# A change to a kernel

A Trainium2 kernel in Tile. Each change is traced through the code before it is run; then its result is given, and at the end why.

## The inputs

From the reference program:

~~~python
D_MODEL = 2048
BATCH = 1
SEQ = 256
DEPTH = 1
MLA_HEADS = 8
MLA_NOPE = 128
MLA_ROPE = 64
MLA_QK = MLA_NOPE + MLA_ROPE
MLA_V = 128
Q_LORA = 512
KV_LORA = 256
ROPE_THETA = 10000.0
Q_BLOCK = 128
ML_HEADS = 8
ML_DQK = 128
ML_DV = 128
ML_CONV = 4
ML_CHUNK = 64
F_BIAS_LO = 3.0
F_BIAS_HI = 6.0
MLA_W = MLA_HEADS * MLA_V
ML_W = ML_HEADS * ML_DV
N_GROUPS = 4
EXP_PER_GROUP = 8
N_EXPERTS = N_GROUPS * EXP_PER_GROUP
TOP_K = 2
D_FF_EXPERT = 512
EPS = 1e-6
IN_SIZES = (Q_LORA, KV_LORA, MLA_ROPE, 2 * ML_HEADS * ML_DQK, ML_HEADS * ML_DV, ML_W, ML_HEADS, ML_HEADS, D_MODEL, D_MODEL)
IN_COLS = Q_LORA + KV_LORA + MLA_ROPE + 2 * ML_HEADS * ML_DQK + ML_HEADS * ML_DV + ML_W + 2 * ML_HEADS + 2 * D_MODEL
kernel_name = "hybrid_mla_mlstm_hmoe_adaln"
~~~

The reference program's inputs, by name, type and shape:

~~~text
x: float32 [1, 256, 2048]
c: float32 [1, 2048]
positions: int32 [1, 256]
w_ada: float32 [1, 2048, 12288]
b_ada: float32 [1, 12288]
norm_mix_g: float32 [1, 2048]
w_in: float32 [1, 2048, 9040]
q_a_norm_g: float32 [1, 512]
w_uq: float32 [1, 512, 1536]
kv_a_norm_g: float32 [1, 256]
w_ukv: float32 [1, 256, 2048]
q_norm_g: float32 [1, 192]
k_norm_g: float32 [1, 192]
conv_w: float32 [1, 4, 2048]
conv_b: float32 [1, 2048]
b_mlstm_gates: float32 [1, 2, 8]
mlstm_norm_g: float32 [1, 1024]
w_proj_a: float32 [1, 1024, 2048]
w_proj_b: float32 [1, 1024, 2048]
w_out: float32 [1, 2048, 2048]
norm_ffn_g: float32 [1, 2048]
w_group: float32 [1, 2048, 4]
b_group: float32 [1, 4]
w_router: float32 [1, 2048, 32]
b_router: float32 [1, 32]
w_gate_e: float32 [1, 32, 2048, 512]
w_up_e: float32 [1, 32, 2048, 512]
w_down_e: float32 [1, 32, 512, 2048]
~~~

## The kernel

This version passes the check below. Parts that the changes do not touch are left out, as marked.

~~~python
from contextlib import ExitStack
import numpy as np
import concourse.bass as bass
import concourse.tile as tile
from concourse import mybir
from concourse._compat import with_exitstack
F32 = mybir.dt.float32
F32R = mybir.dt.float32r
I32 = mybir.dt.int32
U32 = mybir.dt.uint32
AF = mybir.ActivationFunctionType
ALU = mybir.AluOpType
AX = mybir.AxisListType
PSUM = bass.MemoryType.PSUM
P = 128
T = 256
D = 2048
KT = D // P
H = 8
EPS = 1e-6
NE = 32
NEG = -1.0e30
HEAD_QK = 4
A2_BUFS = 38
TURN = [4, 9]
B2 = 12
AHEAD = 6
ADA_NUM, ADA_DEN = 3, 7
GATE_AHEAD = 4
HEAD_N = 7 + HEAD_QK
def _slots(*spec):
    out, n = {}, 0
    for name, w in spec:
        out[name] = slice(n, n + w)
        n += w
    return out, n
COLS, NCOLS = _slots(("b_ada", 96), ("mix_g", 16), ("qa_g", 4), ("kva_g", 2), ("qn_g", 1), ("qr_g", 1), ("kn_g", 1),
                     ("kr_g", 1), ("conv_w", 64), ("conv_b", 16), ("ml_g", 8), ("ffn_g", 16), ("gate_b", 16),
                     ("route_b", 36), ("inv", 1), ("cond", 16))
CONST, NCONST = _slots(("ident", 128), ("ones", 128), ("ustrict", 128), ("iota1", 128), ("giota", 32), ("eiota", 32),
                       ("ltmask", 32), ("static", 32), ("ecol", 1), ("scol", 1))
MASKS, NMASKS = _slots(("causal", 128), ("mask_st", 384), ("upper", 256), ("rot", 128), ("dup", 128), ("sel8", 64))
DENSE = 0
HEAVY = [("dense", 0), ("dense", 1), ("dense", 2), ("stack", 3, 1), ("stack", 4, 1), ("stack", 5, 1), ("stack", 6, 1)]
LIGHT = [("stack", 15, 4), ("stack", 19, 4), ("stack", 23, 4), ("stack", 27, 4), ("stack", 7, 2), ("stack", 9, 2),
         ("stack", 11, 2), ("stack", 13, 2)]
@with_exitstack
def decoder_layer_kernel(ctx, tc, xT, c, pos, cols_d, const_d, mask_d, w_ada, w_head, w_half, w_blk, w_mlv, w_pa, w_pb, w_out,
                         w_uq, w_ukv, w_rt, w_gu, w_dn, outT, probe=lambda *a: None):
    nc = tc.nc
    act, vec, pe, pool = nc.scalar, nc.vector, nc.tensor, nc.gpsimd
    ctx.enter_context(tc.manual_schedule(engines={mybir.EngineType.SP}))
    keep = ctx.enter_context(tc.tile_pool(name="keep", bufs=1))
    psum = ctx.enter_context(tc.tile_pool(name="psum", bufs=8, space=PSUM))
    big = ctx.enter_context(tc.tile_pool(name="big", bufs=9))
    w4 = ctx.enter_context(tc.tile_pool(name="w4", bufs=3))
    def bank(name):
        return psum.tile([P, 512], F32, name=name, tag="bank")
    def u8(name, dt=F32):
        return big.tile([P, 2048], dt, name=name, tag="u8")
    def flat(x):
        return x.rearrange("p a t -> p (a t)")
    def by2(x):
        return x.rearrange("p (a t) -> p a t", t=T)
    xs = keep.tile([P, KT, T], F32, name="xs")
    cols = keep.tile([P, NCOLS], F32, name="cols")
    const = keep.tile([P, NCONST], F32, name="const")
    mod = keep.tile([P, 96], F32, name="mod")
    gs = keep.tile([P, 2, KT], F32, name="gs")
    bada1 = keep.tile([P, 96], F32, name="bada1")
    epsc = keep.tile([P, 1], F32, name="epsc")
    rstd2 = keep.tile([P, T], F32, name="rstd2")
    rtok = keep.tile([P, 2], F32, name="rtok")
    lgc = keep.tile([P, 36], F32, name="lgc")
    lg = keep.tile([P, 2, 40], F32, name="lg")
    def col(name, i=0, n=1, p0=0, p1=P):
        s = COLS[name].start + i
        return cols[p0:p1, s:s + n]
    def con(name, a=0, b=None, p1=P):
        s = CONST[name]
        return const[:p1, s.start + a:(s.stop if b is None else s.start + b)]
    ident, ones = con("ident"), con("ones")
    cond = u8("cond")
    nc.sync.dma_start(cond, c.to_broadcast([P, D]))
    nc.scalar.dma_start(cols, cols_d)
    nc.scalar.dma_start(const, const_d)
    act.activation(cond, cond, AF.Silu)
    for i in range(2):
        nc.sync.dma_start(xs[:, 8 * i:8 * i + 8], xT[:, 8 * i:8 * i + 8])
    vec.memset(epsc, EPS)
    pool.memset(lg, NEG)
    vec.tensor_scalar(bada1, col("b_ada", 0, 96), 1.0, None, op0=ALU.add)
    def ada(i):
        raw = u8("raw")
        nc.sync.dma_start(raw, w_ada[i])
        vec.scalar_tensor_tensor(raw, raw, 1.0, cond, op0=ALU.mult, op1=ALU.mult, accum_out=mod[:, i:i + 1])
    def ada_bias(a, b):
        vec.tensor_tensor(mod[:, a:b], mod[:, a:b], col("b_ada", a, b - a), op=ALU.add)
    def ada_gain(which, k0, k1, base, g):
        s = slice(base + k0, base + k1)
        if k1 - k0 == 1:
            vec.tensor_scalar(gs[:, which, k0:k1], mod[:, s], bada1[:, s], col(g, k0), op0=ALU.add, op1=ALU.mult)
        else:
            vec.tensor_tensor(gs[:, which, k0:k1], mod[:, s], bada1[:, s], op=ALU.add)
            vec.tensor_tensor(gs[:, which, k0:k1], gs[:, which, k0:k1], col(g, k0, k1 - k0), op=ALU.mult)
    def rsqrt(out, ssum, n):
        act.activation(out, ssum, AF.Ln, bias=epsc, scale=1.0 / n)
        act.activation(out, out, AF.Exp, scale=-0.5)
    phase_a = ExitStack()
    a1 = phase_a.enter_context(tc.tile_pool(name="a1", bufs=1))
    a2 = phase_a.enter_context(tc.tile_pool(name="a2", bufs=A2_BUFS))
    masks = a1.tile([P, NMASKS], F32, name="masks")
    nc.scalar.dma_start(masks, mask_d)
    def msk(name, a=0, b=None, p1=P):
        s = MASKS[name]
        return masks[:p1, s.start + a:(s.stop if b is None else s.start + b)]
    def t2(name, dt=F32):
        return a2.tile([P, 512], dt, name=name, tag="t2")
    def pair(name, dt=F32):
        return by2(t2(name, dt))
    def split(raw):
        n = raw.shape[-1]
        hi = w4.tile([P, 1024], F32R, name="whi", tag="whi")[:, :n]
        lo = w4.tile([P, 1024], F32R, name="wlo", tag="wlo")[:, :n]
        act.activation(hi, raw, AF.Copy)
        vec.tensor_tensor(lo, raw, hi.bitcast(F32), op=ALU.subtract)
        return hi, lo
    def split_act(src, name):
        hi, lo = pair(name + "h", F32R), pair(name + "l", F32R)
        act.activation(hi, src, AF.Copy)
        vec.tensor_tensor(lo, src, hi.bitcast(F32), op=ALU.subtract)
        return hi, lo
    def mm3(out, wh, wl, xh, xl, first, last):
        pe.matmul(out, wh, xh, start=first, stop=False)
        pe.matmul(out, wh, xl, start=False, stop=False)
        pe.matmul(out, wl, xh, start=False, stop=last)
    ssum = bank("ssum")
    acc = t2("acc")
    for i in range(8):
        sq = t2("sq") if i else acc
        act.activation(by2(sq), xs[:, 2 * i:2 * i + 2], AF.Square)
        if i:
            pool.tensor_tensor(acc, acc, sq, op=ALU.add)
    for j in range(2):
        pe.matmul(ssum[:, :T], ones, acc[:, j * T:(j + 1) * T], start=j == 0, stop=j == 1)
    rstd = t2("rstd")
    rsqrt(rstd[:, :T], ssum[:, :T], D)
    hh = [u8("hh", F32R).rearrange("p (k t) -> p k t", t=T) for _ in range(2)]
    hl = [u8("hl", F32R).rearrange("p (k t) -> p k t", t=T) for _ in range(2)]
    def hhk(k):
        return hh[k // 8][:, k % 8]
    def hlk(k):
        return hl[k // 8][:, k % 8]
    rest_ada = list(range(32, 48)) + list(range(64, 80)) + list(range(48, 64)) + list(range(80, 96))
    ada_done = {47: lambda: ada_bias(32, 48), 79: lambda: ada_gain(1, 0, KT, 64, "ffn_g"),
                63: lambda: ada_bias(48, 64), 95: lambda: ada_bias(80, 96)}
    side, pend = [], []
    ticks, headless = [0], [False]
    def step():
        while side:
            try:
                next(side[0])
                return
            except StopIteration:
                side.pop(0)
    def tick():
        ticks[0] += 1
        step()
        if headless[0] and rest_ada and (ticks[0] * ADA_NUM) // ADA_DEN > ((ticks[0] - 1) * ADA_NUM) // ADA_DEN:
            i = rest_ada.pop(0)
            ada(i)
            ada_done.get(i, lambda: None)()
    def emit():
        w, fn, after = pend.pop(0)
        fn(*w)
        if after:
            after()
        tick()
    def push(raw, fn, after=None):
        pend.append((split(raw), fn, after))
        if len(pend) > 1:
            emit()
    def flush():
        while pend:
            emit()
    def load(src):
        raw = u8("raw")
        nc.sync.dma_start(raw, src)
        return raw
    def push_block(raw, out, kt, xh, xl, after=None):
        for h in range(kt // 8):
            def fn(wh, wl, h=h):
                for k in range(8):
                    n = h * 8 + k
                    s = slice(k * P, (k + 1) * P)
                    mm3(out, wh[:, s], wl[:, s], xh(n), xl(n), n == 0, n == kt - 1)
            push(raw[:, h * 1024:(h + 1) * 1024], fn, after if h == kt // 8 - 1 else None)
    def evac(src, name, gain=None):
        t = t2(name)
        if gain:
            act.activation(t, src, AF.Identity, scale=col(gain))
        else:
            act.activation(t, src, AF.Copy)
        return by2(t)
    def square(src):
        t = t2("sq")
        act.activation(t, src, AF.Square)
        return by2(t)
# ... lines 209 to 211 left out
    def half_pair(src, half, after):
        raw = load(src[half])
        b = bank("hp")
        for i in range(2):
            push_block(raw[:, i * 1024:(i + 1) * 1024], b[:, i * T:(i + 1) * T], 8, lambda k: hhk(k + 8 * half),
                       lambda k: hlk(k + 8 * half), (lambda: after(b)) if i else None)
# ... lines 218 to 222 left out
                def fn(wh, wl, n0=g * 4 + q * 2):
                    for j in range(2):
                        n = n0 + j
                        k = n + 8 * half
                        ns = slice(j * 512, j * 512 + 512)
                        for tt in range(2):
                            ts = slice(tt * P, (tt + 1) * P)
                            pe.matmul(vb[tt], hhk(k)[:, ts], wh[:, ns], start=n == 0, stop=False)
                            pe.matmul(vb[tt], hlk(k)[:, ts], wh[:, ns], start=False, stop=False)
                            pe.matmul(vb[tt], hhk(k)[:, ts], wl[:, ns], start=False, stop=n == 7)
                push(raw[:, q * 1024:(q + 1) * 1024], fn, (lambda: after(vb)) if g == 1 and q == 1 else None)
            yield
    def keep_part(*keys):
        def after(bs):
            for key, b in zip(keys, bs if isinstance(bs, list) else [bs]):
                part[key] = t2("part")
                act.activation(part[key], b, AF.Copy)
        return after
    def add_part(*keys, then=None):
        def after(bs):
            for key, b in zip(keys, bs if isinstance(bs, list) else [bs]):
                vec.tensor_tensor(part[key], b, part[key], op=ALU.add)
            if then:
                then()
        return after
    def first_halves():
        for i in range(6):
            half_pair(w_half[i], 0, keep_part(("qk", i)))
            yield
        for nh in range(2):
            yield from v_half(nh, 0, keep_part(("v", nh, 0), ("v", nh, 1)))
        for i in range(4):
            half_pair(w_half[6 + i], 0, keep_part(("o", i)))
            yield
    trig = t2("trig")
    cs, sn = trig[:, :T], trig[:, T:]
    def rope_tables():
        pi = a2.tile([P, T], I32, name="pi", tag="t2")
# ... lines 261 to 276 left out
    def conv(i, src):
        if qk[i // 2] is None:
            qk[i // 2] = pair("qk")
        t = qk[i // 2]
        y = t[:, i % 2]
        act.activation(y, src, AF.Identity, bias=col("conv_b", i), scale=col("conv_w", 48 + i))
        for s in (1, 2, 3):
            vec.scalar_tensor_tensor(y[:, s:], src[:, :T - s], col("conv_w", 16 * (3 - s) + i), y[:, s:],
                                     op0=ALU.mult, op1=ALU.add)
        if i % 2:
            act.activation(t, t, AF.Silu)
    def head_out():
        cq.extend(evac(hb[i], "cq") for i in range(2))
        ckv.append(evac(hb[2], "ckv"))
        nar.append(t2("nar"))
        act.activation(nar[0][:, :T], hblk[6], AF.Copy)
        sqc.extend(square(hb[i]) for i in range(3))
        yield
        for i in range(HEAD_QK):
            conv(i, hblk[7 + i])
            yield
        tc.keep_in_program_order(act.activation(trig, trig, AF.Sin))
    def after_head():
        headless[0] = True
        side.extend([head_out(), lora_norm(), k_rope()])
    rope_tables()
    def conv_pair(i):
        for j in range(2):
            conv(HEAD_QK + 2 * i + j, part["qk", i][:, j * T:(j + 1) * T])
            yield
# ... lines 307 to 326 left out
    def rope(src, n):
        w = n * T
        rp = bank("rp")
        pe.matmul(rp[:, :w], msk("rot"), flat(src)[:, :w], start=True, stop=True)
        a, b = pair("ra"), pair("rb")
        for dst, s0, tr in ((a, src, cs), (b, by2(rp), sn)):
            vec.tensor_tensor(dst[:, :n], s0[:, :n], tr[:, None, :].to_broadcast([P, n, T]), op=ALU.mult)
        vec.tensor_tensor(a[:, :n], a[:, :n], b[:, :n], op=ALU.add)
        return a
    stat = {}
    SC = 192.0 ** -0.5
    def sel(h):
        return con("ident", h, h + 1, p1=8).to_broadcast([8, P])
    def head_stat(which, pr, sq, extra):
        for h in range(2):
            p0 = 64 * h
# ... lines 343 to 352 left out
    def q_rope(i):
        yield
        qr[i] = rope(qr[i], 2)
        yield
# ... lines 357 to 361 left out
                def fn(wh, wl, b=b):
                    for j in range(2):
                        for k in range(4):
                            s = slice(j * 512 + k * P, j * 512 + (k + 1) * P)
                            xh, xl = cn[k // 2]
                            mm3(b[:, j * T:(j + 1) * T], wh[:, s], wl[:, s], xh[:, k % 2], xl[:, k % 2], k == 0, k == 3)
                def after(b=b, ch=ch, half=half):
                    s = square(b)
                    if ch == 2:
                        qr[half], sqr[half] = evac(b, "qr", "qr_g"), s
                        side.append(q_rope(half))
                    else:
                        pr = 2 * ch + half
                        qn[pr] = evac(b, "qn", "qn_g")
                        side.append(head_stat("q", pr, s, sqr[pr // 2][:, pr % 2]))
                push(raw[:, half * 1024:(half + 1) * 1024], fn, after)
    def k_rope():
        kb = bank("kb")
        pe.matmul(kb[:, :T], msk("dup", p1=64), nar[0][0:64, :T], start=True, stop=True)
        kd = t2("kd")
        vec.tensor_scalar(kd[:, :T], kb[:, :T], col("kr_g"), None, op0=ALU.mult)
        act.activation(kd[:, T:], kb[:, :T], AF.Square)
        kro.append(None)
        kro.append(kd[:, T:])
        yield
        kro[0] = rope(by2(kd), 1)[:, 0]
        yield
    rq = a1.tile([P, 2, 8], F32, name="rq")
    def qk_scale():
        rows = []
        for which in "qk":
            r = a2.tile([8, T], F32, name="rrow", tag="t2")
# ... lines 394 to 398 left out
        for tt in range(2):
# ... lines 400 to 417 left out
            def fn(wh, wl, bs=bs):
                for i in range(4):
                    for k in range(2):
                        s = slice(i * 256 + k * P, i * 256 + (k + 1) * P)
                        mm3(bs[i // 2][:, (i % 2) * T:(i % 2 + 1) * T], wh[:, s], wl[:, s], xh[:, k], xl[:, k], k == 0, k == 1)
            def after(bs=bs, half=half):
                for i in range(2):
                    s = square(bs[i])
                    kn[2 * half + i] = evac(bs[i], "kn", "kn_g")
                    side.append(head_stat("k", 2 * half + i, s, kro[1]))
# ... lines 428 to 431 left out
            def fn(wh, wl, vb=vb):
                for k in range(2):
                    ns = slice(k * 512, k * 512 + 512)
                    for tt in range(2):
                        ts = slice(tt * P, (tt + 1) * P)
                        pe.matmul(vb[tt], xh[:, k, ts], wh[:, ns], start=k == 0, stop=False)
                        pe.matmul(vb[tt], xl[:, k, ts], wh[:, ns], start=False, stop=False)
                        pe.matmul(vb[tt], xh[:, k, ts], wl[:, ns], start=False, stop=k == 1)
            def after(vb=vb):
                row = []
                for tt in range(2):
                    v = t2("vv")
                    act.activation(v, vb[tt], AF.Copy)
                    row.append(v)
                vv.append(row)
            push(raw[:, nh * 1024:(nh + 1) * 1024], fn, after)
    def vslice(v, st, h):
        return v[h // 4][st][:, (h % 4) * P:(h % 4 + 1) * P]
    oT = [None] * 4
    def score(out, h, ts, ns):
        pr = h // 2
        pe.matmul(out, qn[pr][:, h % 2, ts], kn[pr][:, h % 2, ns], start=True, stop=False)
        pe.matmul(out, qr[pr // 2][:, pr % 2, ts], kr[pr][:, h % 2, ns], start=False, stop=True)
    def softmax(s, h0, nh, w, tt):
        sv = s.rearrange("p (h w) -> p h w", w=w)
        mx = a1.tile([P, 8], F32, name="mx", bufs=4)
        vec.tensor_reduce(mx[:, :nh], sv, axis=AX.X, op=ALU.max)
        vec.scalar_tensor_tensor(mx[:, :nh], mx[:, :nh], -1.0, rq[:, tt, h0:h0 + nh], op0=ALU.mult, op1=ALU.mult)
        for h in range(nh):
            act.activation(sv[:, h], sv[:, h], AF.Exp, bias=mx[:, h:h + 1], scale=rq[:, tt, h0 + h:h0 + h + 1],
                           accum_out=mx[:, 4 + h:5 + h])
        vec.reciprocal(mx[:, 4:4 + nh], mx[:, 4:4 + nh])
        vec.tensor_tensor(sv, sv, mx[:, 4:4 + nh, None].to_broadcast([P, nh, w]), op=ALU.mult)
        return sv
# ... lines 466 to 508 left out
    def ml_v():
        for nh in range(2):
            def then(nh=nh):
                mlv[nh] = [part["v", nh, 0], part["v", nh, 1]]
            for _ in v_half(nh, 1, add_part(("v", nh, 0), ("v", nh, 1), then=then)):
                pass
    ml = {}
    def ml_gates():
        li = a1.tile([P, 2, 8], F32, name="li")
        lf = a1.tile([P, 6, 16], F32, name="lf")
        gb = bank("gb")
        for tt in range(2):
# ... lines 521 to 530 left out
        act.activation(e, e, AF.Exp, scale=-1.0)
        vec.tensor_scalar(u, e, 1.0, None, op0=ALU.add)
# ... lines 533 to 535 left out
        vec.tensor_tensor(d, d, u, op=ALU.mult)
        vec.tensor_tensor(l, l, d, op=ALU.subtract)
        vec.tensor_scalar(f, f, 0.0, None, op0=ALU.min)
        vec.tensor_tensor(nlf, l, f, op=ALU.subtract)
# ... lines 540 to 551 left out
        cb = bank("cb")
# ... lines 553 to 555 left out
        acol = a1.tile([P, 2, 8], F32, name="acol")
        vec.tensor_tensor(acol, cb[:, 0:16].rearrange("p (a h) -> p a h", h=8), li, op=ALU.add)
        sc = [a2.tile([8, 384], F32, name=f"sc{i}", tag="t2") for i in range(2)]
# ... lines 559 to 565 left out
        m = a2.tile([8, 384], F32, name="mrow", tag="t2")
        vec.tensor_copy(m[:, 0:T], sc[i][:, P:])
        vec.tensor_copy(m[:, T:], sc[i][:, T:384])
        em = a2.tile([8, T], F32, name="em", tag="t2")
# ... lines 570 to 578 left out
    def ml_heads():
# ... lines 580 to 606 left out
        dn = a2.tile([8, T], F32, name="dn", tag="t2")
# ... lines 608 to 631 left out
    def pick(lst, i):
        return lambda k: lst[k // 2][i][:, k % 2]
    def pair_gemm(srcs, name, after):
        b = bank(name)
        for i in range(2):
            push_block(load(srcs[i]), b[:, i * T:(i + 1) * T], KT, hhk, hlk, (lambda: after(b)) if i else None)
    def proj_gemm(src, x, after):
        raw = load(src)
        b = bank("pjb")
        for i in range(2):
            push_block(raw[:, i * 1024:(i + 1) * 1024], b[:, i * T:(i + 1) * T], 8, pick(x, 0), pick(x, 1),
                       (lambda: after(b)) if i else None)
    firsts, n_first = first_halves(), 0
    for k in range(KT):
        ada(16 + k)
        ada(k)
# ... lines 648 to 651 left out
        hp = t2("hp")
        vec.scalar_tensor_tensor(hp[:, :T], xs[:, k], gs[:, 0, k:k + 1], rstd[:, :T], op0=ALU.mult, op1=ALU.mult)
        act.activation(hhk(k), hp[:, :T], AF.Identity, bias=mod[:, k:k + 1])
        vec.scalar_tensor_tensor(hlk(k), hp[:, :T], mod[:, k:k + 1], hhk(k).bitcast(F32), op0=ALU.add, op1=ALU.subtract)
        for j0, j1 in ((0, 6), (6, HEAD_N)):
            def fn(wh, wl, j0=j0, j1=j1, k=k):
                for j in range(j0, j1):
                    s = slice((j - j0) * P, (j - j0 + 1) * P)
                    mm3(hblk[j], wh[:, s], wl[:, s], hhk(k), hlk(k), k == 0 and j % 2 == 0,
                        k == KT - 1 and (j % 2 == 1 or j == HEAD_N - 1))
            push(raw[:, j0 * P:j1 * P], fn, after_head if k == KT - 1 and j1 == HEAD_N else None)
        while n_first < 14 * (k - 7) // 8:
            next(firsts)
            n_first += 1
    for _ in firsts:
        pass
    for i in range(6):
        half_pair(w_half[i], 1, add_part(("qk", i), then=lambda i=i: side.append(conv_pair(i))))
        if i == 3:
            q_gemm()
    kv_gemm()
    ml_v()
    side += [qk_scale(), attend(), ml_gates()]
    def gate_out(pr):
        def then():
            so[pr] = part["o", pr]
            act.activation(so[pr], so[pr], AF.Sigmoid)
        return add_part(("o", pr), then=then)
    for pr in range(4):
        half_pair(w_half[6 + pr], 1, gate_out(pr))
    flush()
    side.append(ml_heads())
    mixed, gated, mxs = [None] * 8, [None] * 8, [None] * 8
    def gate(i):
        store, pr = (mixed, i) if i < 8 else (gated, i - 8)
        def after(b):
            store[pr] = t2("mx")
            act.activation(store[pr], b, AF.Sigmoid)
        pair_gemm([w_blk[2 * i + j] for j in range(2)], "ga", after)
    def proj(i):
        pr = i % 8
        src, w = (oT, w_pa) if i < 8 else (hm, w_pb)
        def after(b):
            t = mixed[pr] if i < 8 else gated[pr]
            vec.tensor_tensor(t, b, t, op=ALU.mult)
            if i >= 8:
                vec.tensor_tensor(t, t, mixed[pr], op=ALU.add)
                mxs[pr] = split_act(by2(t), "mx")
        if pr == 0:
            while src[3] is None:
                step()
        proj_gemm(w[pr], src, after)
    for i in range(16 + GATE_AHEAD):
        if i < 16:
            gate(i)
        if i >= GATE_AHEAD:
            proj(i - GATE_AHEAD)
    probe("qn", *qn); probe("qr", *qr); probe("kn", *kn); probe("kr", *kr)
    probe("oTh", *[o[0] for o in oT]); probe("oTl", *[o[1] for o in oT])
    probe("qk", *qk)
    wr = a1.tile([P, KT * 36], F32, name="wr")
    nc.scalar.dma_start(wr, w_rt)
    accs = t2("accs")
    lb = bank("lb")
    last = {}
    ahead = []
    def prefetch():
        n = len(ahead)
        ahead.append(load(w_gu[DENSE, n] if n < 8 else w_dn[DENSE, n - 8]))
    for n in range(KT):
        b = bank("wo")
        def after(b=b, n=n):
            vec.scalar_tensor_tensor(xs[:, n], b[:, :T], mod[:, 32 + n:33 + n], xs[:, n], op0=ALU.mult, op1=ALU.add)
            sq = t2("sq") if n else accs
            act.activation(sq[:, :T], xs[:, n], AF.Square)
            if 0 < n < KT - 1:
                pool.tensor_tensor(accs[:, :T], accs[:, :T], sq[:, :T], op=ALU.add)
            xg = sq[:, T:]
            vec.tensor_scalar(xg, xs[:, n], gs[:, 1, n:n + 1], None, op0=ALU.mult)
            w = wr[:, n * 36:(n + 1) * 36]
            pe.matmul(lb[:, 64:100], mod[:, 48 + n:49 + n].to_broadcast([P, P]), w, start=n == 0, stop=False)
            for tt in range(2):
                ts = slice(tt * P, (tt + 1) * P)
                pe.matmul(lb[:, 128 + 64 * tt:164 + 64 * tt], xg[:, ts], w, start=False, stop=False)
                pe.matmul(lb[:, tt:tt + 1], sq[:, ts], ones[:, 0:1], start=False, stop=n == KT - 1 and tt == 1)
            last[0] = sq
        push_block(load(w_out[n]), b[:, :T], KT, pick(mxs, 0), pick(mxs, 1), after)
        if n >= KT - 6:
            prefetch()
    while len(ahead) < AHEAD:
        prefetch()
    flush()
    while rest_ada:
        tick()
    sb2 = bank("ss2")
    pe.matmul(sb2[:, :T], ones, accs[:, :T], start=True, stop=False)
    pe.matmul(sb2[:, :T], ones, last[0][:, :T], start=False, stop=True)
    rsqrt(rstd2, sb2[:, :T], D)
    rsqrt(rtok, lb[:, 0:2], D)
    vec.tensor_tensor(lgc, lb[:, 64:100], col("route_b", 0, 36), op=ALU.add)
    for tt in range(2):
        for dst, c0, c1 in ((0, 0, 4), (8, 4, 36)):
            o = 128 + 64 * tt
            vec.scalar_tensor_tensor(lg[:, tt, dst:dst + c1 - c0], lb[:, o + c0:o + c1], rtok[:, tt:tt + 1], lgc[:, c0:c1],
                                     op0=ALU.mult, op1=ALU.add)
    probe("hmh", *[o[0] for o in hm]); probe("hml", *[o[1] for o in hm])
    probe("mxh", *[o[0] for o in mxs]); probe("mxl", *[o[1] for o in mxs])
    probe("mod", mod); probe("x1", xs)
    phase_a.close()
    mo = ctx.enter_context(tc.tile_pool(name="mo", bufs=1, reuse_waits="tile"))
    big2 = ctx.enter_context(tc.tile_pool(name="big2", bufs=7, reuse_waits="tile"))
    b2 = ctx.enter_context(tc.tile_pool(name="b2", bufs=B2, reuse_waits="tile"))
    def s2(name, dt=F32):
        return b2.tile([P, 512], dt, name=name, tag="t2b")
    def v8(name, dt=F32):
        return big2.tile([P, 2048], dt, name=name, tag="u8b")
    turn = [0, 1, 9]
    def fetch(src):
        turn[0] += 1
        raw = v8("rawb") if (turn[0] * turn[1]) // turn[2] > ((turn[0] - 1) * turn[1]) // turn[2] else u8("raw")
        nc.sync.dma_start(raw, src)
        return raw
    def load_gu(e, ch):
        if isinstance(e, int):
            return ahead[ch] if ch < len(ahead) else fetch(w_gu[e, ch])
        return fetch(w_gu[bass.ds(e, 1), ch].rearrange("a p k -> p (a k)"))
    def load_dn(e, ch):
        if isinstance(e, int):
            return ahead[ch + 8] if ch + 8 < len(ahead) else fetch(w_dn[e, ch])
        return fetch(w_dn[bass.ds(e, 1), ch].rearrange("a p k -> p (a k)"))
    def small(name, shape, dt=F32):
        return mo.tile(shape, dt, name=name)
# ... lines 784 to 786 left out
    def ghk(k):
        return gh[k // 8][:, k % 8]
    def glk(k):
        return gl[k // 8][:, k % 8]
    def h2_tiles():
        for k in range(KT):
            hp = s2("hp")
            vec.scalar_tensor_tensor(hp[:, :T], xs[:, k], gs[:, 1, k:k + 1], rstd2, op0=ALU.mult, op1=ALU.mult)
            act.activation(hp[:, T:], hp[:, :T], AF.Identity, bias=mod[:, 48 + k:49 + k])
            act.activation(ghk(k), hp[:, :T], AF.Identity, bias=mod[:, 48 + k:49 + k])
            vec.tensor_tensor(glk(k), hp[:, T:], ghk(k).bitcast(F32), op=ALU.subtract)
            if k % 4 == 0:
                rb = [bank("rb") for _ in range(2)]
            for tt in range(2):
                pe.transpose(rb[tt][:, (k % 4) * P:(k % 4 + 1) * P], hp[:, T + tt * P:T + (tt + 1) * P], ident)
            if k % 4 == 3:
                s = slice((k - 3) * P, (k + 1) * P)
                act.activation(h2r[0][:, s], rb[0], AF.Copy)
                vec.tensor_copy(h2r[1][:, s], rb[1])
            yield
    R = {}
    def router():
        m8 = small("m8", [P, 2, 2, 8])
        i8 = small("i8", [P, 2, 2, 8], U32)
        f8 = small("f8", [P, 2, 2, 8])
        sc = small("sc", [P, 2, 8])
        ex = small("ex", [P, 2, 8])
        lm = small("lm", [P, 2, 32])
        for tt in range(2):
            vec.max(m8[:, 0, tt], lg[:, tt, 0:8])
            vec.max_index(i8[:, 0, tt], m8[:, 0, tt], lg[:, tt, 0:8])
        vec.tensor_copy(f8[:, 0], i8[:, 0])
        vec.tensor_scalar(sc[:, :, 0:1], m8[:, 0, :, 0:1], -1.0, None, op0=ALU.mult)
        for tt in range(2):
            act.activation(ex[:, tt], lg[:, tt, 0:8], AF.Exp, bias=sc[:, tt, 0:1], accum_out=sc[:, tt, 1:2])
        vec.reciprocal(sc[:, :, 1:2], sc[:, :, 1:2])
        for tt in range(2):
            vec.tensor_scalar(lm[:, tt], con("giota"), f8[:, 0, tt, 0:1], -NEG, op0=ALU.is_equal, op1=ALU.mult)
        vec.scalar_tensor_tensor(lm, lm, NEG, lg[:, :, 8:40], op0=ALU.add, op1=ALU.add)
        for tt in range(2):
            vec.max(m8[:, 1, tt], lm[:, tt])
            vec.max_index(i8[:, 1, tt], m8[:, 1, tt], lm[:, tt])
        vec.tensor_copy(f8[:, 1], i8[:, 1])
        vec.tensor_tensor(sc[:, :, 2:3], m8[:, 1, :, 1:2], m8[:, 1, :, 0:1], op=ALU.subtract)
        act.activation(sc[:, :, 3:4], sc[:, :, 2:3], AF.Exp)
        vec.tensor_scalar(sc[:, :, 4:5], sc[:, :, 3:4], 1.0, None, op0=ALU.add)
        vec.reciprocal(sc[:, :, 4:5], sc[:, :, 4:5])
        vec.tensor_tensor(sc[:, :, 5:6], sc[:, :, 1:2], sc[:, :, 4:5], op=ALU.mult)
        vec.tensor_tensor(sc[:, :, 6:7], sc[:, :, 5:6], sc[:, :, 3:4], op=ALU.mult)
        oh = small("oh", [P, 2, 2, 32])
        A = small("A", [P, 2, 32])
        cb = small("cb", [P, 2, 32])
        for tt in range(2):
            for j in range(2):
                vec.tensor_scalar(oh[:, j, tt], con("eiota"), f8[:, 1, tt, j:j + 1], None, op0=ALU.is_equal)
            vec.tensor_scalar(cb[:, tt], oh[:, 0, tt], sc[:, tt, 5:6], None, op0=ALU.mult)
            vec.scalar_tensor_tensor(cb[:, tt], oh[:, 1, tt], sc[:, tt, 6:7], cb[:, tt], op0=ALU.mult, op1=ALU.add)
        vec.tensor_tensor(A, oh[:, 0], oh[:, 1], op=ALU.add)
        probe("comb", cb)
        yield
        nb = bank("nb")
        for tt in range(2):
            pe.matmul(nb[:32, 0:32], ones[:, 0:32], A[:, tt], start=tt == 0, stop=tt == 1)
        for tt in range(2):
            pe.matmul(nb[:32, 32:33], A[:, tt], ones[:, 0:1], start=tt == 0, stop=tt == 1)
        cnt = small("cnt", [32, 33])
        rk = small("rk", [32, 64])
        rank = small("rank", [32, 1])
        perm = small("perm", [32, 32])
        vec.tensor_tensor(cnt[:, 0:32], nb[:32, 0:32], con("static", p1=32), op=ALU.add)
        vec.tensor_tensor(cnt[:, 32:33], nb[:32, 32:33], con("scol", p1=32), op=ALU.add)
        vec.scalar_tensor_tensor(rk[:, 0:32], cnt[:, 0:32], cnt[:, 32:33], con("ltmask", p1=32), op0=ALU.is_equal, op1=ALU.mult)
        vec.scalar_tensor_tensor(rk[:, 32:64], cnt[:, 0:32], cnt[:, 32:33], rk[:, 0:32], op0=ALU.is_gt, op1=ALU.add,
                                 accum_out=rank)
        vec.tensor_scalar(perm, con("eiota", p1=32), rank, None, op0=ALU.is_equal)
        yield
        ob = bank("ob")
        pe.matmul(ob[0:1, 0:32], con("ecol", p1=32), perm, start=True, stop=True)
        order = small("order", [1, 32], I32)
        vec.tensor_copy(order, ob[0:1, 0:32])
        R["order"] = order
        yield
        pb = bank("pb")
        us = con("ustrict")
        pe.matmul(pb[:, 0:32], us, A[:, 0], start=True, stop=True)
        pe.matmul(pb[:, 32:64], ones, A[:, 0], start=True, stop=False)
        pe.matmul(pb[:, 32:64], us, A[:, 1], start=False, stop=True)
        qp = small("qp", [P, 2, 2, 32])
        vec.scalar_tensor_tensor(qp[:, 0], pb[:, 0:64].rearrange("p (a e) -> p a e", e=32), 1.0, A, op0=ALU.add, op1=ALU.mult)
        vec.tensor_copy(qp[:, 1], cb)
        yield
        qT = small("qT", [32, 2, T])
        qb = bank("qb")
        for j in range(2):
            for tt in range(2):
                pe.transpose(qb[:32, j * T + tt * P:j * T + (tt + 1) * P], qp[:, j, tt], ident)
        act.activation(flat(qT), qb[:32], AF.Copy)
        yield
        qs = small("qs", [P, 2, 2, 32])
# ... lines 886 to 894 left out
    def expert(r):
        if r not in reg:
            reg[r] = nc.sync.value_load(R["order"][0:1, r:r + 1], min_val=0, max_val=NE - 1)
        return reg[r]
    def accumulate(d, src):
        vec.scalar_tensor_tensor(xs[:, d], src, mod[:, 80 + d:81 + d], xs[:, d], op0=ALU.mult, op1=ALU.add)
    def halves(raw):
        return [split(raw[:, i * 1024:(i + 1) * 1024]) for i in range(2)]
    def ahead1(gen):
        prev = None
        for item in gen:
            if prev is not None:
                yield prev
            prev = item
        yield prev
    def dense(e, weight_sel):
        gb = [bank("gu") for _ in range(4)]
        def gu():
            for ch in range(8):
                raw = load_gu(e(), ch)
                for a in range(2):
                    yield 2 * ch + a, split(raw[:, a * 1024:(a + 1) * 1024])
        for k, (wh, wl) in ahead1(gu()):
            for f in range(4):
                for u in range(2):
                    s = slice(u * 512 + f * P, u * 512 + (f + 1) * P)
                    mm3(gb[f][:, u * T:(u + 1) * T], wh[:, s], wl[:, s], ghk(k), glk(k), k == 0 and u == 0,
                        k == KT - 1 and u == 1)
            yield 0.5
        cw = bank("cw")
        pe.matmul(cw[:, :T], weight_sel(), R["qT"][:, 1], start=True, stop=True)
        wt = s2("wt")
        act.activation(wt[:, :T], cw[:, :T], AF.Copy)
        at = []
        for f2 in range(2):
            t = s2("at")
            for j in range(2):
                dst = t[:, j * T:(j + 1) * T]
                g = gb[2 * f2 + j]
                act.activation(dst, g[:, :T], AF.Silu)
                vec.tensor_tensor(dst, g[:, T:], dst, op=ALU.mult)
                vec.tensor_tensor(dst, dst, wt[:, :T], op=ALU.mult)
            th, tl = s2("ath", F32R), s2("atl", F32R)
            act.activation(th, t, AF.Copy)
            vec.tensor_tensor(tl, t, th.bitcast(F32), op=ALU.subtract)
            at.append((th, tl))
        yield "act"
        def dn():
            for ch in range(4):
                raw = load_dn(e(), ch)
                for a in range(2):
                    yield 2 * ch + a, split(raw[:, a * 1024:(a + 1) * 1024])
# ... lines 947 to 961 left out
    def prep(r0, E):
        C = P // E
        qs = R["qs"]
        G = s2("G")
        gt = [G[:, tt * P:(tt + 1) * P] for tt in range(2)]
        gw = [G[:, T + tt * P:T + (tt + 1) * P] for tt in range(2)]
        for tt in range(2):
# ... lines 969 to 973 left out
        cb = bank("cb")
        for tt in range(2):
            pe.transpose(cb[:, tt * P:(tt + 1) * P], gw[tt], ident)
        gT = s2("gT", F32R)
        wc = mo.tile([P, 1], F32, name="wc", bufs=3)
        vec.tensor_reduce(wc, cb[:, :T], axis=AX.X, op=ALU.add)
        vec.tensor_scalar(gT[:, :T], cb[:, :T], 0.0, None, op0=ALU.is_gt)
        xg = [u8("xg", F32 if E > 1 else F32R) for _ in range(1 if E > 1 else 2)]
        for q in range(4):
# ... lines 983 to 989 left out
            if E == 1:
                vec.tensor_tensor(xg[1][:, s], b, xg[0][:, s].bitcast(F32), op=ALU.subtract)
        return xg, gT, wc
    def mm_wide(out, xh, xl, wh, wl, first, last):
        pe.matmul(out, xh, wh, start=first, stop=False)
        pe.matmul(out, xl, wh, start=False, stop=False)
        pe.matmul(out, xh, wl, start=False, stop=last)
    pre = {}
    def stack(r0, E):
        C = P // E
        xg, gT, wc = pre[r0]
        es = [expert(r0 + j) for j in range(E)]
        gu = [bank("gu") for _ in range(2)]
        def gu_chunks():
            for ch in range(8):
                raws = [load_gu(e, ch) for e in es]
                for a in range(2):
                    yield 2 * ch + a, ([split(raws[0][:, a * 1024:(a + 1) * 1024])] if E == 1 else
                                       [r[:, a * 1024:(a + 1) * 1024] for r in raws])
        for k, ws in ahead1(gu_chunks()):
            for u in range(2):
                us = slice(u * 512, (u + 1) * 512)
                if E == 1:
                    ks = slice(k * P, (k + 1) * P)
                    mm_wide(gu[u], xg[0][:, ks], xg[1][:, ks], ws[0][0][:, us], ws[0][1][:, us], k == 0, k == KT - 1)
                else:
                    for j in range(E):
                        pe.matmul(gu[u][j * C:(j + 1) * C, :], xg[0][:, k * P + j * C:k * P + (j + 1) * C], ws[j][:, us],
                                  start=k == 0, stop=k == KT - 1)
            yield 0.5 * E
        s = s2("s")
        act.activation(s, gu[0], AF.Silu)
        vec.scalar_tensor_tensor(s, gu[1], wc, s, op0=ALU.mult, op1=ALU.mult)
        yield "act"
        ab = bank("ab")
        for f in range(4):
            pe.transpose(ab[:, f * P:(f + 1) * P], s[:, f * P:(f + 1) * P], ident)
        aT = [s2("aT", F32 if E > 1 else F32R) for _ in range(1 if E > 1 else 2)]
        act.activation(aT[0], ab, AF.Copy)
        if E == 1:
            vec.tensor_tensor(aT[1], ab, aT[0].bitcast(F32), op=ALU.subtract)
        def dn_chunks():
            for ch in range(4):
                raws = [load_dn(e, ch) for e in es]
                yield ch, ([halves(raws[0])] if E == 1 else raws)
        def finish(ch, yb):
            yh, yl = s2("yh", F32R), s2("yl", F32R)
            act.activation(yh, yb, AF.Copy)
            vec.tensor_tensor(yl, yb, yh.bitcast(F32), op=ALU.subtract)
            return ch, yh, yl
        def combine(ch, yh, yl):
            for pr in range(2):
                ob = bank("ob")
                for i in range(2):
                    ds_ = slice((2 * pr + i) * P, (2 * pr + i + 1) * P)
                    o = ob[:, i * T:(i + 1) * T]
                    pe.matmul(o, yh[:, ds_], gT[:, :T], start=True, stop=False)
                    pe.matmul(o, yl[:, ds_], gT[:, :T], start=False, stop=True)
                for i in range(2):
                    accumulate(4 * ch + 2 * pr + i, ob[:, i * T:(i + 1) * T])
        done = None
        for ch, ws in dn_chunks():
            yb = bank("yb")
            for f in range(4):
                fs = slice(f * P, (f + 1) * P)
                if E == 1:
                    wh, wl = ws[0][f // 2]
                    o = slice((f % 2) * 512, (f % 2 + 1) * 512)
                    mm_wide(yb, aT[0][:, fs], aT[1][:, fs], wh[:, o], wl[:, o], f == 0, f == 3)
                else:
# ... lines 1060 to 1063 left out
                combine(*done)
            done = finish(ch, yb)
            yield E
        combine(*done)
    route, tiles = router(), h2_tiles()
    first = dense(lambda: DENSE, lambda: con("ident", DENSE, DENSE + 1, p1=32).to_broadcast([32, P]))
    started = 0.0
    probe("h2T", *gh)
    for i in range(max(KT, 8)):
        next(route, None)
        if i < KT:
            next(tiles)
        if i in (7, 11, 15):
            started += next(first)
    def unit(u):
        if u[0] == "dense":
            r = u[1]
            return dense(lambda: expert(r), lambda: R["perm"][:, r:r + 1].to_broadcast([32, P]))
        return stack(u[1], u[2])
    def stream(units, gen=None):
        ready = lambda u: u[0] == "dense" or u[1] in pre
        for i in range(-1 if gen else 0, len(units)):
            if i >= 0:
                if not ready(units[i]):
                    pre[units[i][1]] = prep(*units[i][1:])
                gen = unit(units[i])
            for what in gen:
                if what != "act":
                    yield what
                elif i + 1 < len(units) and not ready(units[i + 1]):
                    pre[units[i + 1][1]] = prep(*units[i + 1][1:])
    heavy, light = stream(HEAVY, first), stream(LIGHT)
    n_heavy, n_light = 12.0 * (1 + len(HEAVY)), 12.0 * sum(u[2] for u in LIGHT)
    done_h, done_l = started, 0.0
    while heavy or light:
        if heavy and (not light or done_h / n_heavy <= done_l / n_light):
            got = next(heavy, None)
            done_h += got or 0
# ... lines 1102 to 1108 left out
    for i in range(4):
        nc.sync.dma_start(outT[:, 4 * i:4 * i + 4], xs[:, 4 * i:4 * i + 4])
_TWO_PI = 2.0 * np.pi
C1 = 6.28125
C2 = float(np.float32(np.floor((_TWO_PI - C1) * 2.0 ** 21) / 2.0 ** 21))
C3 = float(np.float32(_TWO_PI - C1 - C2))
def _constants():
    k = np.zeros((P, NCONST), np.float32)
    m = np.zeros((P, NMASKS), np.float32)
    def put(name, a):
        a = np.asarray(a, np.float32)
        dst, where = (k, CONST) if name in CONST else (m, MASKS)
        dst[:a.shape[0], where[name]] = a
    i = np.arange(P)
    tri = (i[:, None] <= i[None, :]).astype(np.float32)
    caus = np.where(i[None, :] <= i[:, None], 0.0, NEG)
    put("ident", np.eye(P))
    put("ones", np.ones((P, P)))
    put("causal", caus)
    put("mask_st", np.concatenate([caus.T, np.zeros((P, P)), caus.T], 1))
    put("upper", np.concatenate([tri, np.ones((P, P))], 1))
    put("ustrict", i[:, None] < i[None, :])
    rot = np.zeros((P, P))
# ... lines 1132 to 1137 left out
    put("sel8", np.tile(np.eye(8).reshape(1, 64), (P, 1)))
    put("iota1", np.tile(i + 1, (P, 1)))
    e = np.arange(NE)
    put("giota", np.tile(e // 8, (P, 1)))
    put("eiota", np.tile(e, (P, 1)))
    put("ltmask", e[None, :] < e[:, None])
    st = np.where(e == DENSE, -1.0e6, 0.0)
    put("static", np.tile(st, (NE, 1)))
# ... lines 1146 to 1148 left out
def _layout(v):
# ... lines 1150 to 1152 left out
    def blocks(w, nb=1):
        k, n = w.shape
        a = w.reshape(k // P, P, n // (P * nb), nb, P).transpose(2, 1, 3, 0, 4)
        return np.ascontiguousarray(a).reshape(n // (P * nb), P, -1)
# ... lines 1157 to 1172 left out
    wr = pk(np.concatenate([f("w_group")[0], f("w_router")[0]], 1))
# ... lines 1174 to 1178 left out
    def put(name, a):
        cols[:, COLS[name]] = a
# ... lines 1181 to 1195 left out
    put("inv", np.tile(inv, 4)[:, None])
# ... lines 1197 to 1217 left out
def kernel(**inputs):
# ... lines 1219 to 1222 left out
    for name, a in _layout(inputs).items():
        a = np.ascontiguousarray(a)
        arrays[f"in_{name}_dram"] = a
        args.append(nc.dram_tensor(f"in_{name}_dram", a.shape, mybir.dt.from_np(a.dtype), kind="ExternalInput").ap())
    args.append(nc.dram_tensor("out_0_dram", (P, KT, T), F32, kind="ExternalOutput").ap())
# ... lines 1228 to 1233 left out
~~~

## The check

Each version is built for the chip and then run in the instruction-level simulator with its race detector on. The run must end, and the outputs must be finite and agree with the reference within bounds. A version can fail by a data race, a semaphore race, a deadlock, NaN or inf, wrong values, a read of memory that it has not written, or a refusal by the build. The simulator fills memory that was never written with NaN and refuses most reads of bytes that still belong to an earlier tile. Tile gives a tile its slot at its first write; tiles of one tag take their slots in the order in which the code first writes them, while other ready work may be reordered; a deadlock over slots is found when the kernel is built. The race detector takes semaphore waits and drains, with what follows from them, as order. Queue order serves between TensorE's matmuls and transposes, except in the row-tile case below; on another engine it does not order a compute instruction's write after an earlier compute instruction's read, whatever the distance. It also counts as data races, when nothing orders them, two engines on one PSUM bank and 32-partition quadrant, reads included; two matmuls from different row tiles of one tiling mode into one bank and quadrant; and two Pool instructions in which different Q7 cores both read or both write the same 16 partitions, the cores being counted from each operand's start partition. A wait on an engine's compute instruction covers its earlier compute instructions. Most reads of SBUF or PSUM bytes last written under another tensor's name are refused, padding included.

## Change 1, to the kernel above

~~~diff
--- before.py
+++ after.py
@@ -21,7 +21,7 @@
 NE = 32
 NEG = -1.0e30
 HEAD_QK = 4
-A2_BUFS = 38
+A2_BUFS = 32
 TURN = [4, 9]
 B2 = 12
 AHEAD = 6
@@ -70,8 +70,8 @@
     bada1 = keep.tile([P, 96], F32, name="bada1")
     epsc = keep.tile([P, 1], F32, name="epsc")
     rstd2 = keep.tile([P, T], F32, name="rstd2")
-    rtok = keep.tile([P, 2], F32, name="rtok")
-    lgc = keep.tile([P, 36], F32, name="lgc")
+    lsb = keep.tile([36, T], F32, name="lsb")
+    lcol = keep.tile([36, 1], F32, name="lcol")
     lg = keep.tile([P, 2, 40], F32, name="lg")
     def col(name, i=0, n=1, p0=0, p1=P):
         s = COLS[name].start + i
@@ -718,6 +718,9 @@
     def prefetch():
         n = len(ahead)
         ahead.append(load(w_gu[DENSE, n] if n < 8 else w_dn[DENSE, n - 8]))
+    def logit(n, xg):
+        yield
+        pe.matmul(lb[:36, :T + 1], wr[:, n * 36:(n + 1) * 36], xg[:, :T + 1], start=n == 0, stop=n == KT - 1)
     for n in range(KT):
         b = bank("wo")
         def after(b=b, n=n):
@@ -726,15 +729,11 @@
             act.activation(sq[:, :T], xs[:, n], AF.Square)
             if 0 < n < KT - 1:
                 pool.tensor_tensor(accs[:, :T], accs[:, :T], sq[:, :T], op=ALU.add)
-            xg = sq[:, T:]
-            vec.tensor_scalar(xg, xs[:, n], gs[:, 1, n:n + 1], None, op0=ALU.mult)
-            w = wr[:, n * 36:(n + 1) * 36]
-            pe.matmul(lb[:, 64:100], mod[:, 48 + n:49 + n].to_broadcast([P, P]), w, start=n == 0, stop=False)
-            for tt in range(2):
-                ts = slice(tt * P, (tt + 1) * P)
-                pe.matmul(lb[:, 128 + 64 * tt:164 + 64 * tt], xg[:, ts], w, start=False, stop=False)
-                pe.matmul(lb[:, tt:tt + 1], sq[:, ts], ones[:, 0:1], start=False, stop=n == KT - 1 and tt == 1)
+            xg = t2("xg")
+            vec.tensor_scalar(xg[:, :T], xs[:, n], gs[:, 1, n:n + 1], None, op0=ALU.mult)
+            pool.tensor_copy(xg[:, T:T + 1], mod[:, 48 + n:49 + n])
             last[0] = sq
+            side.append(logit(n, xg))
         push_block(load(w_out[n]), b[:, :T], KT, pick(mxs, 0), pick(mxs, 1), after)
         if n >= KT - 6:
             prefetch()
@@ -747,13 +746,11 @@
     pe.matmul(sb2[:, :T], ones, accs[:, :T], start=True, stop=False)
     pe.matmul(sb2[:, :T], ones, last[0][:, :T], start=False, stop=True)
     rsqrt(rstd2, sb2[:, :T], D)
-    rsqrt(rtok, lb[:, 0:2], D)
-    vec.tensor_tensor(lgc, lb[:, 64:100], col("route_b", 0, 36), op=ALU.add)
-    for tt in range(2):
-        for dst, c0, c1 in ((0, 0, 4), (8, 4, 36)):
-            o = 128 + 64 * tt
-            vec.scalar_tensor_tensor(lg[:, tt, dst:dst + c1 - c0], lb[:, o + c0:o + c1], rtok[:, tt:tt + 1], lgc[:, c0:c1],
-                                     op0=ALU.mult, op1=ALU.add)
+    while side:
+        step()
+    act.activation(lcol, lb[:36, T:T + 1], AF.Copy)
+    vec.tensor_tensor(lsb, lb[:36, :T], rstd2[:36], op=ALU.mult)
+    vec.tensor_scalar(lsb, lsb, lcol, None, op0=ALU.add)
     probe("hmh", *[o[0] for o in hm]); probe("hml", *[o[1] for o in hm])
     probe("mxh", *[o[0] for o in mxs]); probe("mxl", *[o[1] for o in mxs])
     probe("mod", mod); probe("x1", xs)
@@ -806,6 +803,13 @@
             yield
     R = {}
     def router():
+        tb = bank("tb")
+        for tt in range(2):
+            pe.transpose(tb[:, tt * P:tt * P + 36], lsb[:, tt * P:(tt + 1) * P], con("ident", 0, 36, p1=36))
+        tv = tb[:, 0:T].rearrange("p (a c) -> p a c", c=P)
+        rb = col("route_b", 0, 36)
+        vec.tensor_tensor(lg[:, :, 0:4], tv[:, :, 0:4], rb[:, None, 0:4].to_broadcast([P, 2, 4]), op=ALU.add)
+        vec.tensor_tensor(lg[:, :, 8:40], tv[:, :, 4:36], rb[:, None, 4:36].to_broadcast([P, 2, 32]), op=ALU.add)
         m8 = small("m8", [P, 2, 2, 8])
         i8 = small("i8", [P, 2, 2, 8], U32)
         f8 = small("f8", [P, 2, 2, 8])
@@ -816,10 +820,6 @@
             vec.max(m8[:, 0, tt], lg[:, tt, 0:8])
             vec.max_index(i8[:, 0, tt], m8[:, 0, tt], lg[:, tt, 0:8])
         vec.tensor_copy(f8[:, 0], i8[:, 0])
-        vec.tensor_scalar(sc[:, :, 0:1], m8[:, 0, :, 0:1], -1.0, None, op0=ALU.mult)
-        for tt in range(2):
-            act.activation(ex[:, tt], lg[:, tt, 0:8], AF.Exp, bias=sc[:, tt, 0:1], accum_out=sc[:, tt, 1:2])
-        vec.reciprocal(sc[:, :, 1:2], sc[:, :, 1:2])
         for tt in range(2):
             vec.tensor_scalar(lm[:, tt], con("giota"), f8[:, 0, tt, 0:1], -NEG, op0=ALU.is_equal, op1=ALU.mult)
         vec.scalar_tensor_tensor(lm, lm, NEG, lg[:, :, 8:40], op0=ALU.add, op1=ALU.add)
@@ -827,22 +827,13 @@
             vec.max(m8[:, 1, tt], lm[:, tt])
             vec.max_index(i8[:, 1, tt], m8[:, 1, tt], lm[:, tt])
         vec.tensor_copy(f8[:, 1], i8[:, 1])
-        vec.tensor_tensor(sc[:, :, 2:3], m8[:, 1, :, 1:2], m8[:, 1, :, 0:1], op=ALU.subtract)
-        act.activation(sc[:, :, 3:4], sc[:, :, 2:3], AF.Exp)
-        vec.tensor_scalar(sc[:, :, 4:5], sc[:, :, 3:4], 1.0, None, op0=ALU.add)
-        vec.reciprocal(sc[:, :, 4:5], sc[:, :, 4:5])
-        vec.tensor_tensor(sc[:, :, 5:6], sc[:, :, 1:2], sc[:, :, 4:5], op=ALU.mult)
-        vec.tensor_tensor(sc[:, :, 6:7], sc[:, :, 5:6], sc[:, :, 3:4], op=ALU.mult)
         oh = small("oh", [P, 2, 2, 32])
         A = small("A", [P, 2, 32])
         cb = small("cb", [P, 2, 32])
         for tt in range(2):
             for j in range(2):
                 vec.tensor_scalar(oh[:, j, tt], con("eiota"), f8[:, 1, tt, j:j + 1], None, op0=ALU.is_equal)
-            vec.tensor_scalar(cb[:, tt], oh[:, 0, tt], sc[:, tt, 5:6], None, op0=ALU.mult)
-            vec.scalar_tensor_tensor(cb[:, tt], oh[:, 1, tt], sc[:, tt, 6:7], cb[:, tt], op0=ALU.mult, op1=ALU.add)
         vec.tensor_tensor(A, oh[:, 0], oh[:, 1], op=ALU.add)
-        probe("comb", cb)
         yield
         nb = bank("nb")
         for tt in range(2):
@@ -866,6 +857,20 @@
         vec.tensor_copy(order, ob[0:1, 0:32])
         R["order"] = order
         yield
+        vec.tensor_scalar(sc[:, :, 0:1], m8[:, 0, :, 0:1], -1.0, None, op0=ALU.mult)
+        for tt in range(2):
+            act.activation(ex[:, tt], lg[:, tt, 0:8], AF.Exp, bias=sc[:, tt, 0:1], accum_out=sc[:, tt, 1:2])
+        vec.reciprocal(sc[:, :, 1:2], sc[:, :, 1:2])
+        vec.tensor_tensor(sc[:, :, 2:3], m8[:, 1, :, 1:2], m8[:, 1, :, 0:1], op=ALU.subtract)
+        act.activation(sc[:, :, 3:4], sc[:, :, 2:3], AF.Exp)
+        vec.tensor_scalar(sc[:, :, 4:5], sc[:, :, 3:4], 1.0, None, op0=ALU.add)
+        vec.reciprocal(sc[:, :, 4:5], sc[:, :, 4:5])
+        vec.tensor_tensor(sc[:, :, 5:6], sc[:, :, 1:2], sc[:, :, 4:5], op=ALU.mult)
+        vec.tensor_tensor(sc[:, :, 6:7], sc[:, :, 5:6], sc[:, :, 3:4], op=ALU.mult)
+        for tt in range(2):
+            vec.tensor_scalar(cb[:, tt], oh[:, 0, tt], sc[:, tt, 5:6], None, op0=ALU.mult)
+            vec.scalar_tensor_tensor(cb[:, tt], oh[:, 1, tt], sc[:, tt, 6:7], cb[:, tt], op0=ALU.mult, op1=ALU.add)
+        probe("comb", cb)
         pb = bank("pb")
         us = con("ustrict")
         pe.matmul(pb[:, 0:32], us, A[:, 0], start=True, stop=True)
~~~

### Trace

**Step 1. The hunks, in order.**
- `A2_BUFS = 38` becomes 32. Tag `t2` in pool `a2` has 32 slots of 2048 bytes per partition.
- `rtok` and `lgc` go. `lsb` [36, 256] and `lcol` [36, 1] join `keep`.
- A generator `logit(n, xg)` does one matmul into `lb[:36, :257]`.
- In `after`, `xg` becomes its own `t2` tile, with a Pool copy into column 256. Five matmuls go, and a generator joins `side`.
- After the loop, `side` is drained, and `lcol` and `lsb` are formed from `lb`.
- `router` gains bank `tb`, two transposes and two adds into `lg`.
- The `sc`, `ex` and `cb` arithmetic moves behind the third yield.

**Step 2. `keep`.** The removed tiles held 8 and 144 bytes, and the new ones hold 1024 and 4. The `a2` pool gives back 6 × 2048 = 12288 bytes. Space does not become tighter in phase A. After `phase_a.close()` the growth is under 1 KiB before padding, and the full total cannot be formed from the printed lines.

**Step 3. Can 32 slots carry the tiles live when attention begins?** The `t2` tiles still wanted when `side += [qk_scale(), attend(), ml_gates()]` is reached:
- `qk`: `qk[i // 2] = pair("qk")` for i = 0..15, so 8 tiles.
- `part["v", nh, tt]`: 4 tiles, kept as `mlv[nh] = [part["v", nh, 0], part["v", nh, 1]]`.
- `part["o", i]`: 4 tiles, written in `first_halves` and later kept as `so[pr]`.
- `qn`: 4, `qr`: 2, `kn`: 4.
- `vv`: 2 rows of 2, so 4.

That makes 8 + 4 + 4 + 4 + 2 + 4 + 4 = 30. `score` also reads `kr[pr][:, h % 2, ns]` for four pairs. The lines that make `kr` are left out. If all four exist before attention, the sum is 34, over 32 and under 38. If they are made one pair at a time, the sum is 31, still before any score tile, `rrow` or `oT` half.

**Step 4. Do these leave early enough?** `qn[pr]` and `kn[pr]` end with pair `pr`'s scores, and `vslice` takes `v[h // 4][st]`, so a `vv` row serves four heads. The first score tile, the first transposed probabilities and the first `oT` pair must be written before the first pair's tiles are all released. With 30 or 34 held, that asks for more than 32 in either reading, if attention uses two temporaries or more; its body is left out.

**Step 5. Is there a count that rests less on `attend`?** The loop over `i in range(16 + GATE_AHEAD)` has `GATE_AHEAD = 4`. At i = 4, `proj(0)` runs `while src[3] is None: step()`, so all of `oT` exists: `pick(x, 0)` and `pick(x, 1)` read a high and a low tile for each of four pairs, 8 tiles. `side` is first in, first out, so the mLSTM generators come after attention. Held at that point:
- `oT` 8, which every `proj(0..7)` reads through `lst[k // 2][i]`, so none leaves before i = 11.
- `qk` 8, `mlv` 4, `so` 4.
- `mixed` 4, gates 0 to 3; gate 4's last block may still be pending.

That is 28. `ml_gates` then writes `sc0` and `sc1` together, plus `mrow` and `em`, all `tag="t2"`: up to 32 with none spare. A gate adds one more `mixed` tile on each trip, to 8 by i = 7. At i = 7 the sum `mixed` 8 + `oT` 8 + `so` 4 + `mlv` 4 + `qk` 8 is 32 before any mLSTM row, less whatever `ml_heads` has finished with. 38 slots leave room; 32 do not appear to.

**Step 6. What happens when a slot is wanted and none is free?** First writes of one tag keep code order. The next `t2` tile waits for a release by a reader, and that reader needs a later `t2` tile (scores before the last read of `qn`, rows before the last read of `qk`). Such a cycle is found when the kernel is built. The new `xg` tile plays no part in this phase.

**Step 7. Does `logit` run in order and to the end?** `after(n)` appends it, the tick that follows reaches its `yield`, and the next tick runs the matmul and pops it. Two ticks come per n. After n = 15, the `while side: step()` loop runs what remains. `start=n == 0` comes first and `stop` last. Closed by that drain, which precedes `act.activation(lcol, ...)`.

**Step 8. Are the new matmul's operands written and legal?** Columns 0..255 of `xg` come from `vec.tensor_scalar`, and column 256 from `pool.tensor_copy`, SBUF to SBUF. The output has 257 fp32 columns, 1028 bytes in one 2 KiB bank. The Trainium skill's PSUM page says `first_mm` clears the bits of the bank over the quadrants written, and `lb` carries only this one group. `mod[:, 48 + n]` is read at the same tick as the removed matmul read it, so `ada_bias(48, 63 + 1)` stands where it stood.

**Step 9. Logits.** `lsb` = `lb` × `rstd2[:36]` + `lcol` is rstd·(xg·w) + shift·w, and `route_b` is added in `router`. Each transpose takes [36, 128] with a 36 × 36 identity into `tb[:, tt*P:tt*P+36]`. Columns 0..3 go to `lg[..., 0:4]`, and 4..35 to 8..39; `pool.memset(lg, NEG)` fills 4..7. The values agree with the old form.

**Step 10. Moved router arithmetic.** `m8` and `lg` still stand, and `cb` is written before `vec.tensor_copy(qp[:, 1], cb)`. `A` needs only `oh`. ScalarE and VectorE both read `lb`; Tile serialises two engines on one bank. No fault here.

**Step 11. Weighing.** The logit rewrite traces clean. The six lost slots do not: 30 printed tiles at attention's start plus `kr` and temporaries, and 28 plus rows plus further `mixed` tiles at i = 4 to 7, run past 32. Some releases sit in unseen lines, which leaves doubt. The forecast is a slot deadlock found at build.

Verdict before the run: it deadlocks (chance of passing: 24 in 100).

### Result

The version deadlocked.

~~~text
DeadlockException: Deadlock detected!
Tile qk_2811 (needed by I-2812, InstActivation from kernel.py::282) is waiting for a slot of tag 't2' of pool 'a2' (bufs=32); all of that tag's slots are held by kn_2570, kn_2574, kn_2613, kn_2617, nar_1695, part_1092, part_1198, part_1335, part_1337, part_1464, part_1466, part_1571, part_1643, part_1770, part_1844, qk_1734, qk_1805, qk_2047, qk_2120, qk_2198, qk_2279, qn_2277, qn_2317, qn_2355, qn_2393, ra_2014, ra_2397, ra_2467, vv_2642, vv_2644, vv_2666, vv_2668.
Tile whi_3643 (needed by I-3645, InstActivation from kernel.py::125) is waiting for a slot of tag 'whi' (without tag= or offset=, a tile's tag is its name) of pool 'w4' (bufs=3); all of that tag's slots are held by whi_3505, whi_3547, whi_3597.
Tile raw_4023 (needed by I-4024, InstDMACopy from kernel.py::95) is waiting for a slot of tag 'u8' of pool 'big' (bufs=9); all of that tag's slots are held by cond_80, hh_127, hh_128, hl_129, hl_130, raw_3595, raw_3687, raw_3771, raw_3945.
If the tiles on a line above must be live at the same time, raise bufs= for their tag or give some of them another tag.
  line 1233, in kernel: with tile.TileContext(nc) as tc:
~~~

## Trying a fix

Steps 3 and 6 found the fault: `qk_2811` wants a `t2` slot, and 4 `kn`, 4 `qn`, 4 `vv`, 3 `ra`, 1 `nar`, 10 `part` and 6 `qk` tiles hold all 32. `A2_BUFS = 32` caused it. The repair restores 38, the count of the passing kernel.

~~~diff
--- before.py
+++ after.py
@@ -22,5 +22,5 @@
 NEG = -1.0e30
 HEAD_QK = 4
-A2_BUFS = 32
+A2_BUFS = 38
 TURN = [4, 9]
 B2 = 12
~~~

The `t2` order up to the `accs` tile is that of the passing kernel, so 38 slots carry it again. Later `xg` adds few tiles beside the 16 of `mxs`. The risk is space: `keep` grows by about 880 bytes in both phases, and left-out tiles hide the total; the printed phase A pools reach roughly 207000 bytes of about 208 KiB. The logit rewrite has not yet run, but traces clean, so a pass is likely. Chance of passing: 84 in 100.

The patched version passed the check.

The pass confirms that 38 slots carry phase A and that the `keep` growth fits. The patched version was not run on a chip. The patch cures the fault for the check and adds no ordering. It gives up one part of the change, the six slots saved, or 12288 bytes per partition. Whether 33 to 37 slots would serve was not tried. The count rests partly on left-out lines.

## Why change 1 failed

By the code, the ten `part` tiles are likely four v, four o and two qk halves not yet convolved. Four conv pairs have run after the four head convs, so the next `conv` does `qk[i // 2] = pair("qk")` and wants slot 33. The qk half that it reads is freed only by the conv that needs the slot.

`qn`, `kn` and `vv` wait for attention, whose own `t2` tiles likely come later in code order. Tiles of one tag are first written in that order, so nothing can overtake. The `whi` and `u8` lines are likely the work queued behind.

The rule comes from the check's text: a slot is given at the first write, and first writes of one tag keep code order. Before the change, the six further slots protected these lines.

On a chip. The build stops while the instructions are being ordered, so no program exists and nothing reaches a chip.

The trace in hindsight. Steps 3 and 6 decided it: 32 slots of `t2` cannot carry the tiles live around attention.

Step 3's "That makes 8 + 4 + 4 + 4 + 2 + 4 + 4 = 30" is short. `nar` and likely `kro[0]` were also held, giving 32. At the stop `qk` had six tiles, with likely two `part` qk halves in the place of the other two.

Steps 4 and 11 place the shortage at scores, `kr` and temporaries. The tile refused was a `qk` in `conv`, and no score or `kr` tile is listed as held.

Step 5's later shortage was not run at 32 slots, and its row counts rest partly on `ml_gates` and `ml_heads`, left out. Its 28 likely leaves out `nar` as well: the message shows it still held, and its remaining reader is likely in `ml_gates`. Steps 3 and 4 lean on unseen `attend`. The pass of the patched version bears out step 11's "The logit rewrite traces clean" for the simulator.

To carry over. When a change lowers the buffer count of a shared tag, list every tile of that tag with a reader still to come, one-off tiles and half-finished partial sums included, at each point where a new one is first written; if the list fills the slots and every release needs the tile that waits or a later one of the tag, the build deadlocks.
